# A change to a kernel

A Trainium2 kernel in Tile for eight cores. Each change is traced through the code before it is run; then its result is given, and at the end why.

## The inputs

From the reference program:

~~~python
D_MODEL = 1024
BATCH = 1
SEQ = 512
DEPTH = 1
DEC_BATCH = 1
DEC_SEQ = 512
PAST_LEN = 128
GRID_W = 64
POOL_WINDOWS = (2, 4, 8, 16)
POOL_GROUP = 128
POOL_WIDTH = POOL_GROUP * len(POOL_WINDOWS)
N_HEADS = 8
N_KV_HEADS = 2
HEAD_DIM = 64
Q_WIDTH = N_HEADS * HEAD_DIM
KV_WIDTH = N_KV_HEADS * HEAD_DIM
ROPE_THETA = 10000.0
Q_BLOCK = 128
IN_WIDTH = POOL_WIDTH + Q_WIDTH + 2 * KV_WIDTH + 2 * D_MODEL
N_KEYS = 128
N_EXPERTS = N_KEYS * N_KEYS
PEER_HEADS = 8
PEER_QDIM = 256
PEER_HALF = PEER_QDIM // 2
PEER_TOPK = 16
TOKEN_CHUNK = 128
EPS = 1e-6
kernel_name = "hybrid_pool_gqa_peer_encoder"
_drawn_inputs = setup_float32
def setup_float32(seed: int = 0) -> dict:
    key = jax.random.key(0)
    ks = jax.random.split(key, 17)
    f32 = jnp.float32
    nrm = lambda k, shape: jax.random.normal(k, shape, f32)
    return {
        "x_prompt": nrm(ks[0], (BATCH, SEQ, D_MODEL)),
        "x_sample": nrm(ks[1], (DEC_BATCH, DEC_SEQ, D_MODEL)),
        "g_mix": 1.0 + 0.05 * nrm(ks[2], (DEPTH, D_MODEL)),
        "w_in": nrm(ks[3], (DEPTH, D_MODEL, IN_WIDTH)) * D_MODEL ** -0.5,
        "pool_w": nrm(ks[4], (DEPTH, len(POOL_WINDOWS), POOL_GROUP, POOL_GROUP)) * POOL_GROUP ** -0.5,
        "pool_scale": 1.0 + 0.1 * nrm(ks[5], (DEPTH, POOL_WIDTH)),
        "q_norm": 1.0 + 0.05 * nrm(ks[6], (DEPTH, HEAD_DIM)),
        "k_norm": 1.0 + 0.05 * nrm(ks[7], (DEPTH, HEAD_DIM)),
        "w_pool_out": nrm(ks[8], (DEPTH, POOL_WIDTH, D_MODEL)) * POOL_WIDTH ** -0.5,
        "w_attn_out": nrm(ks[9], (DEPTH, Q_WIDTH, D_MODEL)) * Q_WIDTH ** -0.5,
        "w_out": nrm(ks[10], (DEPTH, D_MODEL, D_MODEL)) * D_MODEL ** -0.5,
        "g_ffn": 1.0 + 0.05 * nrm(ks[11], (DEPTH, D_MODEL)),
        "w_query": nrm(ks[12], (DEPTH, D_MODEL, PEER_HEADS * PEER_QDIM)) * D_MODEL ** -0.5,
        "sub_keys": nrm(ks[13], (DEPTH, PEER_HEADS, 2, N_KEYS, PEER_HALF)) * PEER_HALF ** -0.5,
        "expert_u": nrm(ks[14], (DEPTH, N_EXPERTS, D_MODEL)) * D_MODEL ** -0.5,
        "expert_v": nrm(ks[15], (DEPTH, N_EXPERTS, D_MODEL)) * 0.25,
        "g_final": 1.0 + 0.05 * nrm(ks[16], (D_MODEL,)),
    }
def setup_float32(seed=0):
    import zlib
    import numpy as np
    out = dict(_drawn_inputs(seed))
    spreads = {}
    factors = {'q_norm': 8.0, 'k_norm': 8.0}
    for name, (base, spread) in spreads.items():
        noise = np.random.default_rng([zlib.crc32(name.encode()), seed]).standard_normal(out[name].shape)
        drawn = base * np.exp(spread * noise) if base else spread * noise
        out[name] = __import__('jax').numpy.asarray(drawn.astype(out[name].dtype))
    for name, factor in factors.items():
        out[name] = (out[name] * factor).astype(out[name].dtype)
    return out
def setup_inputs():
    return {k: jnp.asarray(v).astype(jnp.bfloat16) for k, v in setup_float32(0).items()}
~~~

## The kernel

This version passes the check below.

~~~python
import numpy as np
import concourse.bass as bass
from concourse import mybir
from concourse.masks import make_identity
F32 = mybir.dt.float32
BF = mybir.dt.bfloat16
I32 = mybir.dt.int32
A = mybir.AluOpType
ACT = mybir.ActivationFunctionType
AX = mybir.AxisListType
RG = [list(range(8))]
EPS = 1e-6
NEG = -3.0e38
NU = 10
def input_shard_spec():
    c8 = ("core_a", "core_b", "hbm")
    return {"expert_u": (None, c8, None), "expert_v": (None, c8, None)}
def kernel(tc, ins, outs):
    import ml_dtypes
    nc = tc.nc
    pid = nc.sync.partition_id()
    gid = nc.gpsimd.partition_id()
    tid = nc.tensor.partition_id()
    rows = np.repeat(np.arange(8), 64)
    cols = np.tile(np.arange(64), 8)
    inv = 10000.0 ** (-np.arange(16, dtype=np.float64) / 16)
    ar, ac = rows[:, None] * inv, cols[:, None] * inv
    cos = np.concatenate([np.cos(ar), np.cos(ar), np.cos(ac), np.cos(ac)], 1)
    sin = np.concatenate([-np.sin(ar), np.sin(ar), -np.sin(ac), np.sin(ac)], 1)
    rope_np = np.stack([cos, sin], 1).reshape(4, 128, 2, 64).transpose(1, 2, 0, 3).astype(np.float32).copy()
    band = np.zeros((4, 512, 512), np.float64)
    tt = np.arange(512)
    for g, w in enumerate((2, 4, 8, 16)):
        lo = np.clip(tt - w // 2, 0, 512)
        hi = np.clip(tt + w - w // 2, 0, 512)
        for o in range(512):
            band[g, lo[o]:hi[o], o] += 1.0 / (hi[o] - lo[o])
            band[g, o, o] -= 1.0
    band_np = band.reshape(4, 4, 128, 512).transpose(0, 2, 1, 3).reshape(4, 128, 2048).astype(ml_dtypes.bfloat16)
    sel_np = np.zeros((8, 2), np.float32)
    sel_np[np.arange(8), np.arange(8) % 2] = 1.0
    rope_d = nc.inline_tensor(rope_np, name="ropetab")
    band_d = nc.inline_tensor(band_np, name="bandtab")
    sel_d = nc.inline_tensor(sel_np, name="seltab")
    blk_d = nc.inline_tensor(np.kron(np.eye(16), np.ones((4, 4))).astype(np.float32), name="blktab")
    x_in = [ins["x_prompt"], ins["x_sample"]]
    w_in = ins["w_in"][0].rearrange("(k p) c -> p k c", p=128)
    V, S, G, PE, SY = nc.vector, nc.scalar, nc.gpsimd, nc.tensor, nc.sync
    from contextlib import ExitStack
    with ExitStack() as es:
        main = es.enter_context(tc.sbuf_pool(name="main", bufs=1))
        psum = es.enter_context(tc.psum_pool(name="psum", bufs=1))
        def ps(shape, dt=F32, tag="mm", bufs=3):
            return psum.tile(shape, dt, tag=tag, bufs=bufs, name="ps_" + tag)
        def tp(shape, dt=BF):
            return psum.tile(shape, dt, tag="tp", bufs=2, name="ps_tp")
        def slot(tag, shape, name):
            return main.tile(shape, BF, tag=tag, bufs=1, name=name)
        ident = main.tile([128, 128], BF, name="ident")
        make_identity(nc, ident[:])
        iota_k = main.tile([128, 128], I32, name="iota_k")
        G.iota(iota_k[:], [[1, 128]], base=0, channel_multiplier=0)
        mhalf = main.tile([128, 16], F32, name="mhalf")
        G.memset(mhalf[:], -0.5)
        ET = mybir.EngineType
        p1 = tc.sbuf_pool(name="p1", bufs=1)
        P1 = p1.__enter__()
        xo = main.tile([128, 1024], BF, name="xo")
        gs_nat = P1.tile([16, 128], BF, name="gs_nat")
        rope_t = P1.tile([128, 2, 4, 64], F32, name="rope_t")
        gqk = P1.tile([128, 2, 64], BF, name="gqk")
        wraw = P1.tile([128, 8, 320], BF, tag="g5", name="wraw")
        sel = P1.tile([128, 2], F32, name="sel")
        grp = pid // 4
        pg = pid // 2
        xall = slot("sC0", [128, 8, 1024], "xall")
        xn = [xall[:, u, :] for u in range(8)]
        def load_x(u):
            SY.dma_start(out=xn[u], in_=x_in[u // 4][0, (u % 4) * 128:(u % 4 + 1) * 128, :])
        SY.dma_start(out=gs_nat[0:8, :], in_=ins["g_mix"][0].rearrange("(k p) -> k p", p=128))
        SY.dma_start(out=gs_nat[8:16, :], in_=ins["g_ffn"][0].rearrange("(k p) -> k p", p=128))
        load_x(0)
        SY.dma_start(out=wraw[:, :, 0:64], in_=w_in[:, :, bass.ds(pid * 64 + 512, 64)])
        SY.dma_start(out=wraw[:, :, 64:128], in_=w_in[:, :, bass.ds(grp * 64 + 1024, 64)])
        for u in range(1, 5):
            load_x(u)
        SY.dma_start(out=gqk[:, 0, :], in_=ins["q_norm"][0].partition_broadcast(128))
        SY.dma_start(out=gqk[:, 1, :], in_=ins["k_norm"][0].partition_broadcast(128))
        SY.dma_start(out=rope_t[:], in_=rope_d[:])
        load_x(5)
        load_x(6)
        load_x(7)
        SY.dma_start(out=wraw[:, :, 128:192], in_=w_in[:, :, bass.ds(grp * 64 + 1152, 64)])
        SY.dma_start(out=wraw[:, :, 192:320], in_=w_in[:, :, bass.ds(pg * 128, 128)])
        SY.dma_start(out=sel[:], in_=sel_d[bass.ds(pid, 1), :].squeeze(0).partition_broadcast(128))
        SY.dma_start(out=xo[0:64, :], in_=x_in[0][0, bass.ds(pid * 64, 64), :])
        SY.dma_start(out=xo[64:128, :], in_=x_in[1][0, bass.ds(pid * 64, 64), :])
        bandt = P1.tile([128, 4, 512], BF, tag="k4", name="bandt")
        pw = P1.tile([128, 128], BF, name="pw")
        pscb = P1.tile([128, 1], BF, name="pscb")
        wg = []
        for n in range(4):
            t = slot("u%d" % n, [128, 8, 512], "wg")
            SY.dma_start(out=t[:], in_=w_in[:, :, 1280 + n * 512:1280 + (n + 1) * 512])
            wg.append(t)
            if n == 0:
                SY.dma_start(out=bandt[:], in_=band_d[bass.ds(pg, 1)].squeeze(0).rearrange("p (t n) -> p t n", t=4))
                SY.dma_start(out=pw[:], in_=ins["pool_w"][0, bass.ds(pg, 1)].squeeze(0))
                SY.dma_start(out=pscb[:], in_=ins["pool_scale"][0, bass.ds(pg * 128, 128)].unsqueeze(1))
        un = {}
        def load_u(i):
            if i < 6:
                un[i] = unx[:, i, :]
            else:
                t = main.tile([128, 1024], BF, tag="un", bufs=4, name="un")
                un[i] = t[:]
            return SY.dma_start(out=un[i], in_=ins["expert_u"][0, i * 128:(i + 1) * 128, :])
        wap = slot("sA", [128, 8, 1024], "wap")
        SY.dma_start(out=wap[:, 0:4], in_=ins["w_attn_out"][0].rearrange("(g d) n -> d g n", d=128))
        SY.dma_start(out=wap[:, 4:8], in_=ins["w_pool_out"][0].rearrange("(g d) n -> d g n", d=128))
        wout = slot("sB", [128, 8, 1024], "wout")
        wq = []
        wq_v = ins["w_query"][0].rearrange("(k p) c -> p k c", p=128)
        mansched = tc.manual_schedule(engines={ET.PE, ET.DVE, ET.Activation, ET.SP, ET.Pool})
        mansched.__enter__()
        def warm(n):
            while n > 0:
                pt = ps([128, 8, 128], BF, tag="m1")
                for k in range(min(n, 8)):
                    PE.transpose(pt[:, k, :], ident[:], ident[:])
                n -= 8
        warm(16)
        xT = main.tile([128, 8, 1024], BF, tag="x16", name="xT")
        rx = P1.tile([128, 4, 8], F32, name="rx")
        vv = P1.tile([128, 8, 2, 64], BF, tag="sqv", name="vv")
        psel = P1.tile([128, 4, 128], BF, name="psel")
        fl = lambda ap: ap.rearrange("p t c -> p (t c)")
        def x_transpose(u):
            pt = tp([128, 8, 128])
            for k in range(8):
                PE.transpose(pt[:, k, :], xall[:, u, k * 128:(k + 1) * 128], ident[:])
            return pt
        def x_evac(u, pt, eng):
            (V.tensor_copy if eng is V else S.copy)(xT[:, :, u * 128:(u + 1) * 128], pt[:])
        def x_square(u):
            sq = P1.tile([128, 1024], BF, tag="sq", bufs=1, name="sq")
            S.activation(out=sq[:], in_=xn[u], func=ACT.Square, scale=1.0 / 32, accum_out=rx[:, 0, u:u + 1])
        def x_rms():
            G.tensor_tensor(out=rx[:, 2, :], in0=rx[:, 1, :], in1=mhalf[:, 0:8], op=A.pow)
        gcol = main.tile([128, 16], F32, name="gcol")
        whi = P1.tile([128, 8, 320], BF, name="whi")
        wlo = P1.tile([128, 8, 128], BF, tag="wl", name="wlo")
        wf = P1.tile([128, 8, 128], F32, tag="PT2", bufs=2, name="wf")
        tabs = P1.tile([128, 2, 4, 2, 64], F32, name="tabs")
        gf = P1.tile([128, 2, 64], F32, name="gf")
        def zqk(s):
            zq = ps([128, 4, 128], tag="m1")
            yield zq
            for t in range(4):
                u = s * 4 + t
                for k in range(8):
                    PE.matmul(zq[:, t, :], lhsT=xT[:, k, u * 128:(u + 1) * 128], rhs=whi[:, k, 0:128], start=(k == 0), stop=False)
                for k in range(8):
                    PE.matmul(zq[:, t, :], lhsT=xT[:, k, u * 128:(u + 1) * 128], rhs=wlo[:, k, :], start=False, stop=(k == 7))
                yield
        def gated_weights():
            V.tensor_tensor(out=wf[:], in0=wraw[:, :, 0:128], in1=gb(128), op=A.mult)
            V.tensor_copy(whi[:, :, 0:128], wf[:])
            V.tensor_tensor(out=wlo[:], in0=wf[:], in1=whi[:, :, 0:128], op=A.subtract)
        gb = lambda n: gcol[:, 0:8].unsqueeze(2).to_broadcast([128, 8, n])
        pts = {}
        gpt = ps([128, 16], BF, tag="m1")
        PE.transpose(gpt[:], gs_nat[:], ident[0:16, 0:16])
        V.tensor_copy(gcol[:], gpt[:])
        pts[0] = x_transpose(0)
        warm(16)
        x_square(0)
        x_evac(0, pts[0], V)
        gated_weights()
        pts[1] = x_transpose(1)
        warm(3)
        x_evac(1, pts[1], S)
        x_square(1)
        pts[2] = x_transpose(2)
        warm(4)
        x_evac(2, pts[2], V)
        pts[3] = x_transpose(3)
        x_evac(3, pts[3], S)
        S.activation(out=gf[:, 0, :], in_=gqk[:, 0, :], func=ACT.Copy, scale=0.125)
        S.copy(gf[:, 1, :], gqk[:, 1, :])
        x_square(2)
        for cq in range(2):
            G.tensor_tensor(out=tabs[:, 0, :, cq, :], in0=rope_t[:, 0], in1=gf[:, cq, :].unsqueeze(1).to_broadcast([128, 4, 64]), op=A.mult)
            for ab in range(2):
                o = tabs[:, 1, :, cq, :].rearrange("p t (h b d) -> p t h b d", h=2, b=2)[:, :, :, ab, :]
                i0 = rope_t[:, 1].rearrange("p t (h b d) -> p t h b d", h=2, b=2)[:, :, :, ab, :]
                i1 = gf[:, cq, :].rearrange("p (h b d) -> p h b d", h=2, b=2)[:, :, 1 - ab, :].unsqueeze(1).to_broadcast([128, 4, 2, 16])
                G.tensor_tensor(out=o, in0=i0, in1=i1, op=A.mult)
        G.tensor_tensor(out=whi[:, :, 128:320], in0=wraw[:, :, 128:320], in1=gb(192), op=A.mult)
        z0g = zqk(0)
        zq0 = next(z0g)
        next(z0g)
        pts[4] = x_transpose(4)
        x_evac(4, pts[4], V)
        next(z0g)
        pts[5] = x_transpose(5)
        x_evac(5, pts[5], V)
        x_square(3)
        next(z0g)
        pts[6] = x_transpose(6)
        x_evac(6, pts[6], V)
        next(z0g)
        x_square(4)
        V.tensor_scalar(out=rx[:, 1, 0:4], in0=rx[:, 0, 0:4], scalar1=EPS, scalar2=None, op0=A.add)
        pts[7] = x_transpose(7)
        x_evac(7, pts[7], V)
        cats, qkTs = [], []
        def rope_a(s, zq):
            t1 = P1.tile([128, 4, 128], F32, tag="t1", bufs=1, name="t1")
            t2 = P1.tile([128, 4, 128], F32, tag="t2", bufs=1, name="t2")
            t3 = P1.tile([128, 4, 128], F32, tag="xr", bufs=2, name="t3")
            nr = P1.tile([128, 3, 4, 2], F32, tag="nr", bufs=2, name="nr")
            S.activation(out=t3[:], in_=zq[:], func=ACT.Square, scale=0.125)
            V.tensor_tensor(out=t1[:], in0=zq[:], in1=tabs[:, 0].rearrange("p t c d -> p t (c d)"), op=A.mult)
            yield
            V.tensor_reduce(out=nr[:, 0].rearrange("p t c -> p (t c)"), in_=t3[:].rearrange("p t (c d) -> p (t c) d", c=2), axis=AX.X, op=A.add)
            V.scalar_tensor_tensor(out=nr[:, 1], in0=rx[:, 1, s * 4:s * 4 + 4].unsqueeze(2).to_broadcast([128, 4, 2]), scalar=EPS,
                                   in1=nr[:, 0], op0=A.mult, op1=A.add)
            G.tensor_tensor(out=nr[:, 2], in0=nr[:, 1], in1=mhalf[:, 0:8].rearrange("p (t c) -> p t c", c=2), op=A.pow)
            yield
            v5 = lambda ap: ap.rearrange("p t (c b d) -> p (t c) b d", c=4, b=2)
            for ab in range(2):
                V.tensor_tensor(out=v5(t2[:])[:, :, ab, :], in0=v5(zq[:])[:, :, 1 - ab, :],
                                in1=v5(tabs[:, 1].rearrange("p t c d -> p t (c d)"))[:, :, ab, :], op=A.mult)
            V.tensor_tensor(out=t1[:], in0=t1[:], in1=t2[:], op=A.add)
            yield t1, nr
        def rope_n(t1, nr):
            xr = P1.tile([128, 4, 128], F32, tag="xr", bufs=2, name="xr")
            V.tensor_tensor(out=xr[:].rearrange("p t (c d) -> p t c d", c=2), in0=t1[:].rearrange("p t (c d) -> p t c d", c=2),
                            in1=nr[:, 2].unsqueeze(3).to_broadcast([128, 4, 2, 64]), op=A.mult)
            yield
            cat = P1.tile([128, 3, 4, 2, 64], BF, tag="cat", bufs=2, name="cat")
            kx = xr[:, :, 64:128].unsqueeze(2).to_broadcast([128, 4, 2, 64])
            S.copy(cat[:, 1], kx)
            S.copy(cat[:, 0, :, 0, :], xr[:, :, 0:64])
            yield xr, cat, kx
        def rope_b(xr, cat, kx):
            V.tensor_tensor(out=cat[:, 2], in0=kx, in1=cat[:, 1], op=A.subtract)
            V.tensor_tensor(out=cat[:, 0, :, 1, :], in0=xr[:, :, 0:64], in1=cat[:, 0, :, 0, :], op=A.subtract)
        def rope_c(cat, fill=lambda i: None):
            qkT = P1.tile([128, 3, 512], BF, tag="qkT", bufs=2, name="qkT")
            for cq in (1, 2, 0):
                pt = tp([128, 4, 128])
                for t in range(4):
                    PE.transpose(pt[:, t, :], cat[:, cq, t].rearrange("p a d -> p (a d)"), ident[:])
                S.copy(qkT[:, cq, :], fl(pt[:]))
                fill(cq)
            return qkT
        def zv_mm(zv, us):
            for u in us:
                for k in range(8):
                    PE.matmul(zv[:, u, :], lhsT=xT[:, k, u * 128:(u + 1) * 128], rhs=whi[:, k, 128:192], start=(k == 0), stop=(k == 7))
        def zp_mm(zp, ks):
            for k in ks:
                PE.matmul(zp[:], lhsT=whi[:, k, 192:320], rhs=xT[:, k, bass.ds(tid % 2 * 512, 512)], start=(k == 0), stop=(k == 7))
        def zp_copy(zp):
            S.copy(zT[:], zp[:])
        def zp_t():
            pt = tp([128, 4, 128])
            for t in range(4):
                PE.transpose(pt[:, t, :], zT[:, t * 128:(t + 1) * 128], ident[:])
            return pt
        zT = P1.tile([128, 512], BF, tag="mg", bufs=2, name="zT")
        vs = P1.tile([128, 8, 64], BF, tag="vp0", name="vs")
        rsel = P1.tile([128, 2, 4], F32, tag="vp1", name="rsel")
        def zv_evac(zv):
            V.tensor_tensor(out=vs[:], in0=zv[:], in1=rx[:, 2, :].unsqueeze(2).to_broadcast([128, 8, 64]), op=A.mult)
            G.tensor_copy(vv[:], vs[:].unsqueeze(2).to_broadcast([128, 8, 2, 64]))
        def r_select():
            G.tensor_scalar(out=rsel[:, 0], in0=rx[:, 2, 0:4], scalar1=sel[:, 0:1], scalar2=None, op0=A.mult)
            G.tensor_scalar(out=rsel[:, 1], in0=rx[:, 2, 4:8], scalar1=sel[:, 1:2], scalar2=None, op0=A.mult)
            G.tensor_tensor(out=rsel[:, 0], in0=rsel[:, 0], in1=rsel[:, 1], op=A.add)
        def zp_evac(zp):
            for t in range(4):
                S.activation(out=psel[:, t, :], in_=zp[:, t, :], func=ACT.Copy, scale=rsel[:, 0, t:t + 1])
        send = P1.tile([128, 8, 3, 64], BF, name="send")
        PTs, sms, prs = {}, {}, {}
        scs, pts2_ = {}, {}
        def s_mm(s, t):
            sc = scs[s, t] = ps([128, 512])
            PE.matmul(sc[:], lhsT=qkTs[s][:, 0, t * 128:(t + 1) * 128], rhs=qkTs[s][:, 1, :], start=True, stop=False)
            PE.matmul(sc[:], lhsT=qkTs[s][:, 0, t * 128:(t + 1) * 128], rhs=qkTs[s][:, 2, :], start=False, stop=True)
        def s_ex(s, t):
            sc = scs[s, t]
            sm = P1.tile([128, 4], F32, tag="sm", bufs=4, name="sm")
            V.tensor_reduce(out=sm[:, 0:1], in_=sc[:], axis=AX.X, op=A.max, negate=True)
            pr = P1.tile([128, 512], BF, tag="pr", bufs=4, name="pr")
            S.activation(out=pr[:], in_=sc[:], func=ACT.Exp, bias=sm[:, 0:1], accum_out=sm[:, 1:2])
            sms[s, t], prs[s, t] = sm, pr
        def at_s(s, t):
            s_mm(s, t)
            s_ex(s, t)
        def at_n(s, t):
            sm, pr = sms[s, t], prs[s, t]
            V.reciprocal(sm[:, 2:3], sm[:, 1:2])
            V.tensor_scalar(out=pr[:], in0=pr[:], scalar1=sm[:, 2:3], scalar2=None, op0=A.mult)
        def t_tr(s, t):
            if s not in PTs:
                PTs[s] = P1.tile([128, 4, 512], BF, tag="PT2", bufs=2, name="PT")
            pt = pts2_[s, t] = tp([128, 4, 128])
            for kc in range(4):
                PE.transpose(pt[:, kc, :], prs[s, t][:, kc * 128:(kc + 1) * 128], ident[:])
        def t_cp(s, t, eng):
            (S.copy if eng is S else V.tensor_copy)(PTs[s][:, :, t * 128:(t + 1) * 128], pts2_[s, t][:])
        def at_pv(s):
            po = ps([128, 512])
            for kc in range(4):
                PE.matmul(po[:], lhsT=vv[:, s * 4 + kc].rearrange("p a d -> p (a d)"), rhs=PTs[s][:, kc, :], start=(kc == 0), stop=(kc == 3))
            return S.copy(send[:, :, s, :], po[:].rearrange("p (S c) -> p S c", S=8))
        rso = main.tile([128, 4], F32, name="rso")
        xoT = P1.tile([128, 8, 128], BF, tag="wl", name="xoT")
        tg = P1.tile([128, 4, 512], BF, tag="g5", name="tg")
        def own_t():
            for q in range(2):
                G.tensor_tensor(out=xoT[:, :, q * 64:q * 64 + 64], in0=xT[:, :, bass.ds(gid * 64 + q * 512, 64)], in1=gb(64), op=A.mult)
        def own_sq():
            sq = P1.tile([128, 1024], BF, tag="sq", bufs=1, name="sq")
            S.activation(out=sq[:], in_=xo[:], func=ACT.Square, scale=1.0 / 32, accum_out=rso[:, 0:1])
        def own_a():
            V.tensor_scalar(out=rso[:, 1:2], in0=rso[:, 0:1], scalar1=EPS, scalar2=None, op0=A.add)
            G.tensor_tensor(out=rso[:, 2:3], in0=rso[:, 1:2], in1=mhalf[:, 0:1], op=A.pow)
        def own_b():
            V.tensor_scalar(out=rso[:, 3:4], in0=rso[:, 2:3], scalar1=0.5, scalar2=None, op0=A.mult)
        pzs = {}
        def gate_k(n, ks):
            if 0 in ks:
                pzs[n] = ps([128, 512], tag="m1")
            for k in ks:
                PE.matmul(pzs[n][:], lhsT=xoT[:, k, :], rhs=wg[n][:, k, :], start=(k == 0), stop=(k == 7))
        def gate_mm(n, hf):
            gate_k(n, range(4 * hf, 4 * hf + 4))
        def gate_act(n):
            S.activation(out=tg[:, n, :], in_=pzs[n][:], func=ACT.Tanh, scale=rso[:, 3:4])
        z1g = zqk(1)
        zq1 = next(z1g)
        ra0 = rope_a(0, zq0)
        next(ra0)
        for u in range(5, 8):
            x_square(u)
        for _ in range(4):
            next(z1g)
        next(ra0)
        tn0 = next(ra0)
        own_t()
        V.tensor_scalar(out=rx[:, 1, 4:8], in0=rx[:, 0, 4:8], scalar1=EPS, scalar2=None, op0=A.add)
        ra1 = rope_a(1, zq1)
        rn0 = rope_n(*tn0)
        next(rn0)
        next(ra1)
        rc0 = next(rn0)
        zv = ps([128, 8, 64], tag="m1")
        zv_mm(zv, range(8))
        next(ra1)
        rope_b(*rc0)
        tn1 = next(ra1)
        qkTs.append(rope_c(rc0[1], lambda i: gate_k(0, {1: (0, 1), 2: (), 0: (2, 3, 4)}[i])))
        rn1 = rope_n(*tn1)
        next(rn1)
        s_mm(0, 0)
        s_mm(0, 1)
        x_rms()
        r_select()
        own_sq()
        rc1 = next(rn1)
        zp = ps([128, 512], tag="m1")
        zp_mm(zp, range(4))
        s_ex(0, 0)
        s_ex(0, 1)
        own_a()
        rope_b(*rc1)
        at_n(0, 0)
        s_mm(0, 2)
        qkTs.append(rope_c(rc1[1], lambda i: gate_k(0, {1: (), 2: (5, 6, 7), 0: ()}[i])))
        s_ex(0, 2)
        zv_evac(zv)
        s_mm(0, 3)
        t_tr(0, 0)
        at_n(0, 1)
        t_cp(0, 0, V)
        own_b()
        s_ex(0, 3)
        zp_mm(zp, (4, 5))
        t_tr(0, 1)
        at_n(0, 2)
        t_cp(0, 1, S)
        gate_act(0)
        s_mm(1, 0)
        s_ex(1, 0)
        zp_mm(zp, (6, 7))
        zp_copy(zp)
        t_tr(0, 2)
        t_cp(0, 2, V)
        s_mm(1, 1)
        s_ex(1, 1)
        s_mm(1, 2)
        at_n(0, 3)
        zp_evac(zp_t())
        gate_k(1, (0, 1, 2))
        s_ex(1, 2)
        t_tr(0, 3)
        at_n(1, 0)
        t_cp(0, 3, V)
        s_mm(1, 3)
        t_tr(1, 0)
        s_ex(1, 3)
        at_n(1, 1)
        t_cp(1, 0, V)
        at_pv(0)
        t_tr(1, 1)
        t_cp(1, 1, S)
        at_n(1, 2)
        pp = ps([128, 512], tag="m1")
        for t in range(4):
            PE.matmul(pp[:], lhsT=psel[:, t, :], rhs=bandt[:, t, :], start=(t == 0), stop=(t == 3))
        poolT = P1.tile([128, 512], BF, tag="mg", bufs=2, name="poolT")
        t_tr(1, 2)
        at_n(1, 3)
        t_cp(1, 2, V)
        S.copy(poolT[:], pp[:])
        t_tr(1, 3)
        t_cp(1, 3, V)
        psc = P1.tile([128, 1], F32, name="psc")
        V.tensor_copy(psc[:], pscb[:])
        pm = ps([128, 512], tag="m1")
        PE.matmul(pm[:], lhsT=pw[:], rhs=poolT[:], start=True, stop=True)
        sent = at_pv(1)
        V.tensor_scalar(out=send[:, :, 2, :], in0=pm[:].rearrange("p (S c) -> p S c", S=8), scalar1=psc[:], scalar2=None, op0=A.mult)
        recv = P1.tile([128, 8, 3, 64], BF, name="recv")
        with tc.collective(replica_groups=RG, shared_outs=[recv[:]], sems=1) as cc:
            inc = cc.remote_dma_broadcast_einops(recv[:].rearrange("p r j c -> p r (j c)"), send[:].rearrange("p r j c -> p r (j c)"),
                                                 remote_sem=cc.sems[0], rearrange="R p S c -> S p R c")
            cc.wait_inc(cc.sems[0], inc, acquire=[recv[:]])
        gate_k(1, (3, 4, 5, 6, 7))
        gate_act(1)
        for n in (2, 3):
            gate_mm(n, 0)
            gate_mm(n, 1)
            gate_act(n)
        ut = [slot("u%d" % n, [128, 4, 1024], "ut") for n in range(4)]
        def transpose_u(i, eng, tag="m1"):
            u_evac(i, u_tr(i, tag), eng)
        def u_tr(i, tag="m1"):
            pt = ps([128, 8, 128], BF, tag=tag)
            for k in range(8):
                PE.transpose(pt[:, k, :], (unx[:, i, k * 128:(k + 1) * 128] if i < 6 else un[i][:, k * 128:(k + 1) * 128]), ident[:])
            return pt
        def u_evac(i, pt, eng):
            (V.tensor_copy if eng is V else S.copy)(ut[i // 4][:, i % 4, :], pt[:].rearrange("p k j -> p (k j)"))
        unx = main.tile([128, 8, 1024], BF, tag="x16", name="unx")
        for i in range(6):
            load_u(i)
        kn = unx[:, 6:8, :].rearrange("p a (b c) -> p (a b) c", c=256)
        SY.dma_start(out=kn, in_=ins["sub_keys"][0].rearrange("h p (k j) d -> (p k) h (j d)", j=2))
        for i in range(6, 8):
            load_u(i)
        def load_after(ld, ev):
            tc.add_manual_dep(ld.ins, ev.ins.name, mybir.DependencyInfo(mybir.DependencyClass.Sync, mybir.DependencyReason.DATA), reason="after the exchange")
        for k in (0, 4):
            ld = SY.dma_start(out=wout[:, k:k + 4], in_=ins["w_out"][0].rearrange("(k p) n -> p k n", p=128)[:, k:k + 4])
            load_after(ld, sent)
        ra = P1.tile([128, 4, 128], BF, tag="vp0", name="ra")
        rm = P1.tile([128, 4, 128], BF, tag="vp1", name="rm")
        r4 = recv[:].rearrange("p (g b) j c -> p g b (j c)", b=2)
        V.tensor_copy(ra[0:64], r4[0:64, :, 0, 0:128])
        got = V.tensor_copy(ra[64:128], r4[64:128, :, 1, 0:128])
        S.copy(rm[:].rearrange("p g (b c) -> p g b c", b=2), r4[:, :, :, 128:192])
        mT = P1.tile([128, 8, 128], BF, tag="qkT", bufs=2, name="mT")
        x2 = main.tile([128, 1024], F32, name="x2")
        r2 = main.tile([128, 4], F32, name="r2")
        pas, pbs, pts2, mgs = [], [], [], []
        for n in range(2):
            nsl = slice(n * 512, (n + 1) * 512)
            tag = "mm" if n == 0 else "m1"
            pas.append(ps([128, 512], tag=tag))
            pbs.append(ps([128, 512], tag=tag))
            for g in range(4):
                PE.matmul(pas[n][:], lhsT=ra[:, g, :], rhs=wap[:, g, nsl], start=(g == 0), stop=(g == 3))
            for g in range(4):
                PE.matmul(pbs[n][:], lhsT=rm[:, g, :], rhs=wap[:, 4 + g, nsl], start=(g == 0), stop=(g == 3))
            mg = P1.tile([128, 512], BF, tag="mg", bufs=2, name="mg")
            m1 = P1.tile([128, 512], F32, tag="t1", bufs=1, name="m1")
            m2 = P1.tile([128, 512], F32, tag="t2", bufs=1, name="m2")
            V.scalar_tensor_tensor(out=m2[:], in0=tg[:, 2 + n, :], scalar=1.0, in1=pas[n][:], op0=A.add, op1=A.mult)
            V.scalar_tensor_tensor(out=m1[:], in0=tg[:, n, :], scalar=1.0, in1=pbs[n][:], op0=A.add, op1=A.mult)
            V.tensor_tensor(out=mg[:], in0=m1[:], in1=m2[:], op=A.add)
            mgs.append(mg)
        px = [ps([128, 512]), ps([128, 512], tag="m1")]
        def mg_t(n):
            pt = tp([128, 4, 128])
            for k in range(4):
                PE.transpose(pt[:, k, :], mgs[n][:, k * 128:(k + 1) * 128], ident[:])
            S.copy(mT[:, 4 * n:4 * n + 4, :], pt[:])
        def out_mm(m, n):
            for k in range(4 * n, 4 * n + 4):
                PE.matmul(px[m][:], lhsT=mT[:, k, :], rhs=wout[:, k, m * 512:(m + 1) * 512], start=(k == 0), stop=(k == 7))
        mg_t(0)
        out_mm(0, 0)
        mg_t(1)
        out_mm(1, 0)
        out_mm(0, 1)
        out_mm(1, 1)
        for n in range(2):
            nsl = slice(n * 512, (n + 1) * 512)
            V.scalar_tensor_tensor(out=x2[:, nsl], in0=px[n][:], scalar=0.5, in1=xo[:, nsl], op0=A.mult, op1=A.add)
            sq = P1.tile([128, 512], BF, tag="sq", bufs=1, name="sq")
            S.activation(out=sq[:], in_=x2[:, nsl], func=ACT.Square, scale=1.0 / 32, accum_out=r2[:, n:n + 1])
        V.tensor_scalar(out=r2[:, 2:3], in0=r2[:, 0:1], scalar1=r2[:, 1:2], scalar2=EPS, op0=A.add, op1=A.add)
        G.tensor_tensor(out=r2[:, 3:4], in0=r2[:, 2:3], in1=mhalf[:, 0:1], op=A.pow)
        keysT = main.tile([128, 16, 128], BF, tag="ky", name="keysT")
        def keys_t(b):
            pt = ps([128, 8, 128], BF)
            for j in range(8):
                PE.transpose(pt[:, j, :], kn[:, b * 4 + j // 2, (j % 2) * 128:(j % 2 + 1) * 128], ident[:])
            return pt
        def keys_evac(b, pt, engs):
            for j in range(2):
                (S.copy if engs[j] is S else V.tensor_copy)(keysT[:, b * 8:b * 8 + 8, :].rearrange("d (h p) (k j) -> d j h p k", p=2, j=2)[:, j],
                                                            pt[:].rearrange("d (h j) (p k) -> d j h p k", j=2, p=2)[:, j])
        h2T = main.tile([128, 8, 128], BF, name="h2T")
        h2ns = []
        pu = {i: u_tr(i) for i in range(3)}
        u_evac(1, pu[1], V)
        kt0 = keys_t(0)
        kt1 = keys_t(1)
        pu[3] = u_tr(3, "mm")
        u_evac(0, pu[0], S)
        for n in range(2):
            h2n = P1.tile([128, 512], BF, tag="mg", bufs=2, name="h2n")
            normed = V.tensor_scalar(out=h2n[:], in0=x2[:, n * 512:(n + 1) * 512], scalar1=r2[:, 3:4], scalar2=None, op0=A.mult)
            h2ns.append(h2n)
        pts3 = []
        for n in range(2):
            pt = tp([128, 4, 128])
            for k in range(4):
                PE.transpose(pt[:, k, :], h2ns[n][:, k * 128:(k + 1) * 128], ident[:])
            V.tensor_tensor(out=h2T[:, 4 * n:4 * n + 4, :], in0=pt[:], in1=gcol[:, 8 + 4 * n:12 + 4 * n].unsqueeze(2).to_broadcast([128, 4, 128]), op=A.mult)
        pu[4] = u_tr(4)
        pu[5] = u_tr(5)
        u_evac(2, pu[2], S)
        keys_evac(0, kt0, (S, S))
        keys_evac(1, kt1, (V, V))
        u_evac(3, pu[3], S)
        u_evac(4, pu[4], V)
        u_evac(5, pu[5], V)
        for hf in range(2):
            t = slot("sC%d" % hf, [128, 8, 1024], "wq")
            for c in range(2):
                SY.dma_start(out=t[:, :, c * 512:(c + 1) * 512], in_=wq_v[:, :, hf * 1024 + c * 512:hf * 1024 + (c + 1) * 512])
            wq.append(t)
        p1.__exit__(None, None, None)
        h2A = main.tile([128, 8, 8, 128], BF, tag="x16", name="h2A")
        with tc.collective(replica_groups=RG, shared_outs=[h2A[:]], sems=1) as cc:
            inc = cc.remote_dma_broadcast_einops(h2A[:].rearrange("p r k c -> p r (k c)"), h2T[:].rearrange("p k c -> p (k c)"),
                                                 remote_sem=cc.sems[0], repeat="R p c -> S p R c")
            cc.wait_inc(cc.sems[0], inc, acquire=[h2A[:]])
        P3 = es.enter_context(tc.sbuf_pool(name="p3", bufs=1, reuse_waits="tile"))
        qT = P3.tile([128, 16, 128], BF, tag="f4", name="qT")
        qn = P3.tile([128, 16, 128], BF, tag="qn", name="qn")
        sv = P3.tile([128, 16, 16], F32, name="sv")
        def q_mm(b):
            pq = ps([128, 512])
            for k in range(8):
                PE.matmul(pq[:], lhsT=h2T[:, k, :], rhs=wq[b // 2][:, k, (b % 2) * 512:(b % 2 + 1) * 512], start=(k == 0), stop=(k == 7))
            return S.copy(qn[:, b * 4:b * 4 + 4, :].rearrange("p h d -> p (h d)"), pq[:])
        def q_t(b):
            pt = tp([128, 4, 128])
            for j in range(4):
                PE.transpose(pt[:, j, :], qn[:, b * 4 + j, :], ident[:])
            S.copy(qT[:, b * 4:b * 4 + 4, :], pt[:])
        def q_score(b):
            pq = ps([128, 4, 128])
            for j in range(4):
                hp = b * 4 + j
                PE.matmul(pq[:, j, :], lhsT=qT[:, hp, :], rhs=keysT[:, hp, :], start=True, stop=True)
            pk = P3.tile([128, 4, 128], F32, tag="pk", bufs=2, name="pk")
            V.scalar_tensor_tensor(out=pk[:].bitcast(I32), in0=pq[:].bitcast(I32), scalar=-128, in1=iota_k[:].unsqueeze(1).to_broadcast([128, 4, 128]),
                                   op0=A.bitwise_and, op1=A.bitwise_or)
            for j in range(4):
                hp = b * 4 + j
                V.max(out=sv[:, hp, 0:8], in_=pk[:, j, :])
                V.match_replace(out=pk[:, j, :], in_to_replace=sv[:, hp, 0:8], in_values=pk[:, j, :], imm_value=NEG)
                V.max(out=sv[:, hp, 8:16], in_=pk[:, j, :])
        hid = [slot("sA", [128, 16, 512], "hid"), slot("sB", [128, 16, 512], "hid")]
        Gr = [slot("sC%d" % s, [128, 8, 16, 64], "Gr") for s in range(2)]
        def mm1(g):
            i, s = divmod(g, 2)
            if s == 0 and 2 <= i < 10:
                transpose_u(i + 6, S)
            pa = ps([128, 512], tag="m1")
            for k in range(8):
                PE.matmul(pa[:], lhsT=ut[i // 4][:, i % 4, k * 128:(k + 1) * 128], rhs=h2A[:, :, k, s * 64:s * 64 + 64], start=(k == 0), stop=(k == 7))
            S.activation(out=hid[s][:, i, :], in_=pa[:], func=ACT.Gelu)
        q0 = q_mm(0)
        transpose_u(6, V)
        transpose_u(7, V)
        for i in range(8, 16):
            load_after(load_u(i), q0)
        q_mm(1)
        q_t(0)
        q_mm(2)
        q_score(0)
        q_t(1)
        q_mm(3)
        q_score(1)
        q_t(2)
        mm1(0)
        q_score(2)
        q_t(3)
        mm1(1)
        q_score(3)
        mansched.__exit__(None, None, None)
        mansched = tc.manual_schedule(engines={ET.PE, ET.Activation})
        mansched.__enter__()
        for g in range(2, 8):
            mm1(g)
        mm1_next = 10
        svv = sv[:].rearrange("p (h c) a -> p h c a", c=2)
        idx = P3.tile([128, 2, 8, 16], I32, name="idx")
        dd = P3.tile([128, 2, 8, 16], F32, name="dd")
        svc = P3.tile([128, 2, 8, 16], F32, name="svc")
        for c in range(2):
            V.tensor_scalar(out=idx[:, c], in0=svv[:, :, c, :].bitcast(I32), scalar1=127, scalar2=(7 if c == 0 else 0),
                            op0=A.bitwise_and, op1=A.logical_shift_left)
            V.tensor_scalar(out=svc[:, c].bitcast(I32), in0=svv[:, :, c, :].bitcast(I32), scalar1=-128, scalar2=None, op0=A.bitwise_and)
            V.tensor_tensor(out=dd[:, c], in0=svc[:, c], in1=svc[:, c, :, 0:1].to_broadcast([128, 8, 16]), op=A.subtract)
        V.tensor_scalar(out=dd[:, 0], in0=dd[:, 0], scalar1=-1.0, scalar2=None, op0=A.add)
        cand = P3.tile([128, 8, 50], F32, name="cand")
        cij = P3.tile([128, 8, 50], I32, name="cij")
        off = 0
        for a, nb in enumerate([16, 8, 5, 4, 3, 2, 2, 2]):
            V.tensor_tensor(out=cand[:, :, off:off + nb], in0=dd[:, 0, :, a:a + 1].to_broadcast([128, 8, nb]), in1=dd[:, 1, :, 0:nb], op=A.add)
            G.tensor_tensor(out=cij[:, :, off:off + nb], in0=idx[:, 0, :, a:a + 1].to_broadcast([128, 8, nb]), in1=idx[:, 1, :, 0:nb], op=A.add)
            off += nb
        V.tensor_tensor(out=cand[:, :, 42:50], in0=dd[:, 0, :, 8:16], in1=dd[:, 1, :, 0:1].to_broadcast([128, 8, 8]), op=A.add)
        G.tensor_tensor(out=cij[:, :, 42:50], in0=idx[:, 0, :, 8:16], in1=idx[:, 1, :, 0:1].to_broadcast([128, 8, 8]), op=A.add)
        V.scalar_tensor_tensor(out=cand[:].bitcast(I32), in0=cand[:].bitcast(I32), scalar=-16384, in1=cij[:], op0=A.bitwise_and, op1=A.bitwise_or)
        ts = P3.tile([128, 8, 16], F32, name="ts")
        for h in range(8):
            V.max(out=ts[:, h, 0:8], in_=cand[:, h, :])
            V.match_replace(out=cand[:, h, :], in_to_replace=ts[:, h, 0:8], in_values=cand[:, h, :], imm_value=NEG)
            V.max(out=ts[:, h, 8:16], in_=cand[:, h, :])
        ge = P3.tile([128, 8, 16], F32, name="ge")
        one = main.tile([128, 1], F32, name="one")
        G.memset(one[:], 1.0)
        S.activation(out=ge[:], in_=ts[:], func=ACT.Exp, bias=one[:])
        mm1(8)
        mm1(9)
        gz = P3.tile([128, 2, 8], F32, name="gz")
        V.tensor_reduce(out=gz[:, 0, :], in_=ge[:], axis=AX.X, op=A.add)
        V.reciprocal(gz[:, 1, :], gz[:, 0, :])
        gij = P3.tile([128, 3, 128], BF, name="gij")
        V.tensor_tensor(out=gij[:, 2, :].rearrange("p (h k) -> p h k", h=8), in0=ge[:], in1=gz[:, 1, :].unsqueeze(2).to_broadcast([128, 8, 16]), op=A.mult)
        ij = P3.tile([128, 2, 128], I32, name="ij")
        tsi = ts[:].rearrange("p h k -> p (h k)").bitcast(I32)
        V.tensor_scalar(out=ij[:, 0, :], in0=tsi, scalar1=16383, scalar2=7, op0=A.bitwise_and, op1=A.logical_shift_right)
        V.tensor_scalar(out=ij[:, 1, :], in0=tsi, scalar1=127, scalar2=None, op0=A.bitwise_and)
        V.tensor_copy(gij[:, 0:2, :], ij[:])
        pt = tp([128, 3, 128])
        for c in range(3):
            PE.transpose(pt[:, c, :], gij[:, c, :], ident[:])
        gT = P3.tile([128, 3, 128], BF, name="gT")
        V.tensor_copy(gT[:], pt[:])
        NCH = 8
        iot = P3.tile([128, 128, NCH], BF, name="iot")
        G.iota(iot[:], [[1, 128], [0, NCH]], base=0, channel_multiplier=0, allow_small_or_imprecise_dtypes=True)
        Gs = [P3.tile([128, 8, 16, 64], BF, tag="w16b", bufs=2, name="Gs") for _ in range(2)]
        for s in range(2):
            for q in range(64 // NCH):
                c0 = s * 64 + q * NCH
                oab = P3.tile([128, 2, 128, NCH], BF, tag="o4", bufs=2, name="oab")
                oa, ob = oab[:, 0], oab[:, 1]
                bc = lambda x: gT[:, x, c0:c0 + NCH].unsqueeze(1).to_broadcast([128, 128, NCH])
                V.tensor_tensor(out=ob, in0=iot[:], in1=bc(1), op=A.is_equal)
                V.tensor_tensor(out=oa, in0=iot[:], in1=bc(0), op=A.is_equal)
                (G if q % 4 else V).tensor_tensor(out=oa, in0=oa, in1=bc(2), op=A.mult)
                for _ in range(2 if s == 0 and q == 0 else 1):
                    mm1(mm1_next)
                    mm1_next += 1
                for e in range(NCH // 4):
                    pgt = ps([128, 4, 128])
                    for c in range(4):
                        PE.matmul(pgt[:, c, :], lhsT=ob[:, :, e * 4 + c], rhs=oa[:, :, e * 4 + c], start=True, stop=True)
                    dst = Gs[s][:].rearrange("p S i c -> p (S i) c")[:, :, q * NCH + e * 4:q * NCH + e * 4 + 4]
                    src = pgt[:].rearrange("p c i -> p i c")
                    S.copy(dst, src)
            with tc.collective(replica_groups=RG, shared_outs=[Gr[s][:]], sems=1) as cc:
                inc = cc.remote_dma_broadcast_einops(Gr[s][:].rearrange("p r i c -> p r (i c)"), Gs[s][:].rearrange("p r i c -> p r (i c)"),
                                                     remote_sem=cc.sems[0], rearrange="R p S c -> S p R c")
                cc.wait_inc(cc.sems[0], inc, acquire=[Gr[s][:]])
        while mm1_next < 32:
            mm1(mm1_next)
            mm1_next += 1
        mansched.__exit__(None, None, None)
        vt = [slot("u%d" % n, [128, 4, 1024], "vt") for n in range(4)]
        for n in range(4):
            SY.dma_start(out=vt[n][:], in_=ins["expert_v"][0, n * 512:(n + 1) * 512, :].rearrange("(i j) n -> j i n", j=128))
        gfin = P3.tile([128, 1024], BF, name="gfin")
        SY.dma_start(out=gfin[:], in_=ins["g_final"][:].partition_broadcast(128))
        yall = main.tile([128, 8, 1024], BF, tag="x16", name="yall")
        acc = P3.tile([128, 1024], BF, tag="pk", bufs=2, name="acc")
        yn = P3.tile([128, 1024], BF, tag="pk", bufs=2, name="yn")
        x3 = P3.tile([128, 1024], F32, tag="f4", name="x3")
        r3 = P3.tile([128, 4], F32, name="r3")
        epst = P3.tile([128, 2], F32, name="epst")
        G.memset(epst[:, 0:1], EPS)
        accl = main.tile([64, 2, 256], BF, tag="un", bufs=4, name="accl")
        ynl = main.tile([64, 2, 256], BF, tag="un", bufs=4, name="ynl")
        x3l = P3.tile([64, 2, 256], F32, tag="qn", name="x3l")
        x2l = main.tile([64, 2, 256], F32, tag="ky", name="x2l")
        r3l = P3.tile([64, 2, 4], F32, name="r3l")
        gl = P3.tile([64, 256], BF, name="gl")
        for l in range(2):
            SY.dma_start(out=x2l[:, l, :], in_=x2[96 + 16 * l:112 + 16 * l, :])
        SY.dma_start(out=gl[:], in_=ins["g_final"][:].partition_broadcast(16))
        blk = P3.tile([64, 64], F32, name="blk")
        SY.dma_start(out=blk[:], in_=blk_d[:])
        def finish_rows(hs):
            for n in range(2):
                nsl = slice(n * 512, (n + 1) * 512)
                got = V.tensor_tensor(out=x3[hs, nsl], in0=x2[hs, nsl], in1=acc[hs, nsl], op=A.add)
                S.activation(out=yn[hs, nsl], in_=x3[hs, nsl], func=ACT.Square, scale=1.0 / 32, accum_out=r3[hs, n:n + 1])
            V.tensor_scalar(out=r3[hs, 2:3], in0=r3[hs, 0:1], scalar1=r3[hs, 1:2], scalar2=EPS, op0=A.add, op1=A.add)
            G.tensor_tensor(out=r3[hs, 3:4], in0=r3[hs, 2:3], in1=mhalf[hs, 0:1], op=A.pow)
            V.tensor_tensor(out=x3[hs, :], in0=x3[hs, :], in1=gfin[hs, :], op=A.mult)
            yield got
            V.tensor_scalar(out=yn[hs, 0:512], in0=x3[hs, 0:512], scalar1=r3[hs, 3:4], scalar2=None, op0=A.mult)
            S.activation(out=yn[hs, 512:1024], in_=x3[hs, 512:1024], func=ACT.Copy, scale=r3[hs, 3:4])
            yield
        def finish_last(l):
            got = V.tensor_tensor(out=x3l[:, l], in0=x2l[:, l], in1=accl[:, l], op=A.add)
            S.activation(out=ynl[:, l], in_=x3l[:, l], func=ACT.Square, scale=1.0 / 32, accum_out=r3l[:, l, 0:1])
            V.tensor_tensor(out=x3l[:, l], in0=x3l[:, l], in1=gl[:], op=A.mult)
            pr_ = ps([64, 1])
            PE.matmul(pr_[:], lhsT=blk[:], rhs=r3l[:, l, 0:1], start=True, stop=True)
            S.activation(out=r3l[:, l, 3:4], in_=pr_[:], func=ACT.Sqrt, bias=epst[0:64, 0:1])
            V.reciprocal(r3l[:, l, 2:3], r3l[:, l, 3:4])
            V.tensor_scalar(out=ynl[:, l], in0=x3l[:, l], scalar1=r3l[:, l, 2:3], scalar2=None, op0=A.mult)
            return got
        def reduce_last(part, l):
            reduce_rows(part.rearrange("p (b n) -> p b n", b=4), accl[:, l], pat="R (S c) b n -> S (c b) n")
        def share_last(l):
            with tc.collective(replica_groups=RG, shared_outs=[yln[:, l]], sems=1, stream="share") as cc:
                inc = cc.remote_dma_broadcast_einops(yln[:, l], ynl[:, l], remote_sem=cc.sems[0], repeat="R p n -> S p R n")
                cc.wait_inc(cc.sems[0], inc, acquire=[yln[:, l]])
            def store(after):
                st = SY.dma_start(out=outs[1][0].rearrange("(r c) (b n) -> c b r n", r=8, b=4)[32 + 16 * l:48 + 16 * l], in_=yln[:, l])
                if after is not None:
                    tc.add_manual_dep(st.ins, after.ins.name, mybir.DependencyInfo(mybir.DependencyClass.Sync, mybir.DependencyReason.DATA), reason="after the reduction in flight")
            return store
        hgs, parts = {}, {}
        def gated(s, q):
            hv = hid[s][:].rearrange("p i (r c) -> p i r c", r=8)[:, :, :, q * 16:q * 16 + 16]
            gv = Gr[s][:].rearrange("p r i c -> p i r c")[:, :, :, q * 16:q * 16 + 16]
            hg = P3.tile([128, 16, 8, 16], BF, tag="o4", bufs=2, name="hg")
            got = V.tensor_tensor(out=hg[:], in0=hv, in1=gv, op=A.mult)
            hgs[s, q] = hg
            return got
        def mm2(s, q, part, t, rows=None, last=None, last_at=None):
            po = [ps([128, 512], tag="m1"), ps([128, 512])]
            order = [(n, i) for n in range(2) for i in range(16)]
            if (s, q) == (0, 0):
                order = [(n, i) for i0 in (0, 12) for n in range(2) for i in range(i0, 12 if i0 == 0 else 16)]
            got = None
            for n, i in order:
                PE.matmul(po[n][:], lhsT=hgs[s, q][:, i, :, :].rearrange("p r c -> p (r c)"), rhs=vt[i // 4][:, i % 4, n * 512:(n + 1) * 512], start=(i == 0), stop=(i == 15))
                if (n, i) == (0, 15):
                    S.copy(part[:, t, 0:512], po[0][:])
                if (n, i) == (1, last_at):
                    got = last()
            if rows is not None:
                fin = finish_rows(rows)
                got = next(fin)
            if last_at is not None:
                evac = S.copy(part[:, t, 512:1024], po[1][:])
                return evac
            if q == 2 and s == 1:
                S.copy(part[:, t, 512:768], po[1][:, 0:256])
                V.tensor_copy(part[:, t, 768:1024], po[1][:, 256:512])
            else:
                V.tensor_copy(part[:, t, 512:1024], po[1][:])
            if rows is not None:
                next(fin)
            return got
        def reduce_rows(part, dst, pat="R (S c) t n -> S (t c) n"):
            with tc.collective(replica_groups=RG, shared_outs=[dst], shared_ins=[part], sems=1) as cc:
                inc = cc.remote_dma_broadcast_einops(dst, part, remote_sem=cc.sems[0], reduce=pat, op=A.add)
                cc.wait_inc(cc.sems[0], inc, acquire=[dst], acquire_for_writing=[part])
        def share(src, dst, s, c0, cn):
            with tc.collective(replica_groups=RG, shared_outs=[dst], sems=1, stream="share") as cc:
                inc = cc.remote_dma_broadcast_einops(dst, src, remote_sem=cc.sems[0], repeat="R p n -> S p R n")
                cc.wait_inc(cc.sems[0], inc, acquire=[dst])
            def store(after):
                st = SY.dma_start(out=outs[s][0].rearrange("(r c) n -> c r n", r=8)[c0:c0 + cn], in_=dst)
                tc.add_manual_dep(st.ins, after.ins.name, mybir.DependencyInfo(mybir.DependencyClass.Sync, mybir.DependencyReason.DATA), reason="after the reduction in flight")
            return store
        def new_part(nq):
            return P3.tile([128, nq, 1024], BF, tag="w16b", bufs=2, name="part")
        mansched = tc.manual_schedule(engines={ET.PE, ET.DVE, ET.Activation, ET.Pool, ET.SP})
        mansched.__enter__()
        h0, h1 = slice(0, 64), slice(64, 96)
        gated(0, 0)
        gated(0, 1)
        p0 = new_part(4)
        mm2(0, 0, p0, 0)
        g02 = gated(0, 2)
        table = S.activation(out=epst[:, 1:2], in_=epst[:, 0:1], func=ACT.Sqrt)
        load_after(table, g02)
        mm2(0, 1, p0, 1)
        gated(0, 3)
        mm2(0, 2, p0, 2)
        gated(1, 0)
        mm2(0, 3, p0, 3)
        gated(1, 1)
        reduce_rows(p0[:], acc[h0, :])
        p1_ = new_part(2)
        mm2(1, 0, p1_, 0, rows=h0)
        gated(1, 2)
        st0 = share(yn[h0, :], yall[h0], 0, 0, 64)
        mm2(1, 1, p1_, 1)
        reduce_rows(p1_[:], acc[h1, :])
        st0(gated(1, 3))
        y1 = slot("sA", [128, 8, 1024], "y1")
        yln = main.tile([64, 2, 8, 256], BF, tag="sC0", name="yln")
        p2 = new_part(1)
        mm2(1, 2, p2, 0, rows=h1)
        reduce_last(p2[:, 0, :], 0)
        st1 = share(yn[h1, :], y1[h1], 1, 0, 32)
        p3 = new_part(1)
        fl0 = []
        evac = mm2(1, 3, p3, 0, last=lambda: fl0.append(finish_last(0)), last_at=4)
        st1(fl0[0])
        st2 = share_last(0)
        reduce_last(p3[:, 0, :], 1)
        st2(evac)
        finish_last(1)
        share_last(1)(None)
        mansched.__exit__(None, None, None)
~~~

## The check

Each version is built for the chip and then run in the instruction-level simulator with its race detector on. The run must end, and the outputs must be finite and agree with the reference within bounds. A version can fail by a data race, a semaphore race, a deadlock, NaN or inf, wrong values, a read of memory that it has not written, or a refusal by the build. The simulator fills memory that was never written with NaN and refuses most reads of bytes that still belong to an earlier tile. Tile gives a tile its slot at its first write; tiles of one tag take their slots in the order in which the code first writes them, while other ready work may be reordered; a deadlock over slots is found when the kernel is built.

## Change 1, to the kernel above

~~~diff
--- before.py
+++ after.py
@@ -135,8 +135,8 @@
         vv = P1.tile([128, 8, 2, 64], BF, tag="sqv", name="vv")
         psel = P1.tile([128, 4, 128], BF, name="psel")
         fl = lambda ap: ap.rearrange("p t c -> p (t c)")
-        def x_transpose(u):
-            pt = tp([128, 8, 128])
+        def x_transpose(u, tag="tp"):
+            pt = tp([128, 8, 128]) if tag == "tp" else ps([128, 8, 128], BF)
             for k in range(8):
                 PE.transpose(pt[:, k, :], xall[:, u, k * 128:(k + 1) * 128], ident[:])
             return pt
@@ -156,7 +156,7 @@
         def zqk(s):
             zq = ps([128, 4, 128], tag="m1")
             yield zq
-            for t in range(4):
+            for t in (0, 1, 2, 3):
                 u = s * 4 + t
                 for k in range(8):
                     PE.matmul(zq[:, t, :], lhsT=xT[:, k, u * 128:(u + 1) * 128], rhs=whi[:, k, 0:128], start=(k == 0), stop=False)
@@ -196,24 +196,14 @@
                 i0 = rope_t[:, 1].rearrange("p t (h b d) -> p t h b d", h=2, b=2)[:, :, :, ab, :]
                 i1 = gf[:, cq, :].rearrange("p (h b d) -> p h b d", h=2, b=2)[:, :, 1 - ab, :].unsqueeze(1).to_broadcast([128, 4, 2, 16])
                 G.tensor_tensor(out=o, in0=i0, in1=i1, op=A.mult)
-        G.tensor_tensor(out=whi[:, :, 128:320], in0=wraw[:, :, 128:320], in1=gb(192), op=A.mult)
         z0g = zqk(0)
         zq0 = next(z0g)
-        next(z0g)
-        pts[4] = x_transpose(4)
-        x_evac(4, pts[4], V)
-        next(z0g)
-        pts[5] = x_transpose(5)
-        x_evac(5, pts[5], V)
+        for _ in range(4):
+            next(z0g)
         x_square(3)
-        next(z0g)
-        pts[6] = x_transpose(6)
-        x_evac(6, pts[6], V)
-        next(z0g)
-        x_square(4)
         V.tensor_scalar(out=rx[:, 1, 0:4], in0=rx[:, 0, 0:4], scalar1=EPS, scalar2=None, op0=A.add)
-        pts[7] = x_transpose(7)
-        x_evac(7, pts[7], V)
+        for u in range(4, 8):
+            pts[u] = x_transpose(u, "tp" if u < 6 else "mm")
         cats, qkTs = [], []
         def rope_a(s, zq):
             t1 = P1.tile([128, 4, 128], F32, tag="t1", bufs=1, name="t1")
@@ -341,45 +331,54 @@
             gate_k(n, range(4 * hf, 4 * hf + 4))
         def gate_act(n):
             S.activation(out=tg[:, n, :], in_=pzs[n][:], func=ACT.Tanh, scale=rso[:, 3:4])
+        ra0 = rope_a(0, zq0)
+        next(ra0)
+        x_evac(5, pts[5], S)
+        next(ra0)
+        x_evac(4, pts[4], V)
+        tn0 = next(ra0)
+        G.tensor_tensor(out=whi[:, :, 128:320], in0=wraw[:, :, 128:320], in1=gb(192), op=A.mult)
+        x_evac(6, pts[6], V)
         z1g = zqk(1)
         zq1 = next(z1g)
-        ra0 = rope_a(0, zq0)
-        next(ra0)
-        for u in range(5, 8):
-            x_square(u)
         for _ in range(4):
             next(z1g)
-        next(ra0)
-        tn0 = next(ra0)
+        for u in range(4, 6):
+            x_square(u)
+        rn0 = rope_n(*tn0)
+        next(rn0)
+        x_evac(7, pts[7], V)
+        rc0 = next(rn0)
+        x_square(6)
+        x_square(7)
+        rope_b(*rc0)
         own_t()
         V.tensor_scalar(out=rx[:, 1, 4:8], in0=rx[:, 0, 4:8], scalar1=EPS, scalar2=None, op0=A.add)
         ra1 = rope_a(1, zq1)
-        rn0 = rope_n(*tn0)
-        next(rn0)
         next(ra1)
-        rc0 = next(rn0)
         zv = ps([128, 8, 64], tag="m1")
-        zv_mm(zv, range(8))
+        qkTs.append(rope_c(rc0[1], lambda i: zv_mm(zv, {1: range(2), 2: range(2, 4), 0: ()}[i])))
         next(ra1)
-        rope_b(*rc0)
-        tn1 = next(ra1)
-        qkTs.append(rope_c(rc0[1], lambda i: gate_k(0, {1: (0, 1), 2: (), 0: (2, 3, 4)}[i])))
-        rn1 = rope_n(*tn1)
-        next(rn1)
         s_mm(0, 0)
         s_mm(0, 1)
+        tn1 = next(ra1)
+        zv_mm(zv, range(4, 8))
+        rn1 = rope_n(*tn1)
+        s_ex(0, 0)
         x_rms()
+        next(rn1)
         r_select()
-        own_sq()
+        s_mm(0, 2)
+        gate_k(0, (0, 1, 2))
         rc1 = next(rn1)
+        s_ex(0, 1)
         zp = ps([128, 512], tag="m1")
         zp_mm(zp, range(4))
-        s_ex(0, 0)
-        s_ex(0, 1)
+        own_sq()
         own_a()
         rope_b(*rc1)
         at_n(0, 0)
-        s_mm(0, 2)
+        gate_k(0, (3, 4))
         qkTs.append(rope_c(rc1[1], lambda i: gate_k(0, {1: (), 2: (5, 6, 7), 0: ()}[i])))
         s_ex(0, 2)
         zv_evac(zv)
~~~

### Trace

1. Hunks in order.
 - `x_transpose(u, tag="tp")`: the PSUM tile comes from tag `tp` (2 bufs) or tag `mm` (3 bufs), shape [128, 8, 128] BF.
 - `zqk`: `range(4)` becomes `(0, 1, 2, 3)`; PSUM tile on `m1`, reads of `xT`, `whi`, `wlo`.
 - The Pool multiply into `whi[:, :, 128:320]` leaves its early place. Transposes and evacuations of u = 4..6 leave the spaces between the `z0g` trips. `x_square(4)` leaves. All four transposes now follow the `rx` add: u = 4, 5 on `tp`, u = 6, 7 on `mm`.
 - The rope section: `ra0` starts first; `x_evac` of 5, 4, 6, then `zqk(1)`, then squares, `rope_n`, `x_evac(7, pts[7], V)`, `own_t`, `zv`, `s_mm`, `s_ex`, `gate_k`, `own_sq`, all reordered. Buffers: `xT`, `rx`, `xr`, `t1`, `sq`, `wl`, PSUM tags `tp`, `mm`, `m1`.

2. Operand size of the new PSUM tiles. 8 x 128 BF elements are 2048 bytes per partition, one bank. The bank total is unchanged: 3 `mm`, 3 `m1`, 2 `tp`, eight in all. The transposes write bf16 from bf16 input, and the Trainium skill's PSUM page allows a transpose to write its input dtype uncast; unit step and even runs keep each element at its own address. Legal.

3. `for t in (0, 1, 2, 3)` gives the same t values in the same order. No effect.

4. Could `tp` slots close a cycle? First writes run pts 0, 1, 2, 3, 4, 5, then the `rope_c` tiles. With 2 slots, pts 4 needs pts 2 evacuated by V and pts 5 needs pts 3 evacuated by S; both evacuations stand well before. The first `rope_c` tiles need pts 4 and 5 freed, by `x_evac(5, pts[5], S)` and `x_evac(4, pts[4], V)`, both earlier on their queues. Closes.

5. Could `mm` slots close a cycle? First writes: pts 6, pts 7, sc(0,0), sc(0,1), sc(0,2), sc(0,3). sc(0,1) needs `x_evac(6)`, sc(0,2) needs `x_evac(7)`, sc(0,3) needs `s_ex(0, 0)`. All three come before the `s_mm` that needs them, in code order. The evacuations on V wait on PE transposes already issued. Closes.

6. `m1`: after the warm tiles come zq0, zq1, zv, pzs[0], zp. pzs[0] needs zq0 freed; its last reads are the `t2` products in the third `next(ra0)`, long before `gate_k(0, (0, 1, 2))`. zp needs zq1 freed; its last reads are in `tn1 = next(ra1)`, before `zp_mm(zp, range(4))`. Closes.

7. Who writes each part of `xT` before `zqk(1)` reads it? The generator body is `yield zq`, then for each t: sixteen matmuls with `lhsT=xT[:, k, u * 128:(u + 1) * 128]`, u = s * 4 + t, then `yield`. For s = 1:
 - `zq1 = next(z1g)` only makes the tile.
 - trip 1 of `for _ in range(4): next(z1g)`: t = 0, u = 4, columns 512:640. Writer `x_evac(4, pts[4], V)`, above. Covered.
 - trip 2: u = 5, columns 640:768. Writer `x_evac(5, pts[5], S)`, above. Covered.
 - trip 3: u = 6, columns 768:896. Writer `x_evac(6, pts[6], V)`, the line before `z1g = zqk(1)`. Covered.
 - trip 4: t = 3, u = 7, columns 896:1024. The only writer is `x_evac(7, pts[7], V)`.
 In the changed text that evacuation stands after the four trips, after `x_square(4)`, `x_square(5)` and the first `next(rn0)`.

8. Does some generator delay hide this, so that the u = 7 matmuls are emitted later? There are five `next` calls on `z1g`: one to reach `yield zq`, four to run t = 0..3. The fourth loop trip resumes after the t = 2 yield, emits all sixteen u = 7 matmuls and stops at the t = 3 yield. They are emitted before the evacuation. No delay.

9. Does Tile reorder the two? Dependencies are recorded from the accesses as the instructions are traced. The matmul comes first, so the recorded edge is write-after-read: `x_evac(7)` waits for the matmuls. PE and DVE are both in `manual_schedule`, so each keeps its code order too. `pts[7]` itself is filled by the PE transposes earlier, but it is PSUM and not `xT`. The matmuls have no producer for columns 896:1024.

10. What lies in those bytes? `xT` is the first tile of tag `x16` in `main`, bufs 1; `unx`, `h2A` and `yall` come later in the code. No earlier tile of the slot wrote them, and no other line writes `xT[:, :, 896:1024]`. They were never written, and the simulator holds NaN there. Sixteen matmuls take it into `zq1[:, 3, :]`, which rope would carry into q and k of sample rows 384:512. The read comes before any such spread.

11. Could the moved evacuation turn this into a race or a hang instead? The write-after-read edge orders the pair, so no race. The u = 7 matmuls wait on nothing from V after that point: `whi` and `wlo` come from `gated_weights`, and the zq1 slot comes from released warm tiles. No hang.

12. Other reads of late `xT`: `own_t` reads `xT[:, :, bass.ds(gid * 64 + q * 512, 64)]`, after `x_evac(7)`. `zv_mm(zv, range(4, 8))` and `zp_mm` are later still. `zv_mm` inside `rope_c` covers u = 0..3, and the rest follow: all eight once. The Pool multiply into `whi[:, :, 128:320]` precedes each `zv_mm`. Closes.

13. `rx`: the add over `rx[:, 0, 4:8]` follows `x_square` of 4, 5, 6 and 7; the add over 0:4 follows `x_square(3)`. `x_rms` follows both. `r_select` follows `x_rms`. Closes.

14. SBUF tags. `xr` first writes: t3 of ra0, xr of rn0, t3 of ra1, xr of rn1; t3 of ra0 is read by its reduce before t3 of ra1 needs the slot. `t1` of ra1 follows the first `next(rn0)`, the last read of t1 of ra0. `wl`: `xoT` in `own_t` follows the last `wlo` read, in `zqk(1)`. `own_a` follows `own_sq`. Closes.

15. Weighing. Slot orders, shapes and statistics hold. One fault is certain on every schedule: trip 4 of `z1g` reads `xT[:, k, 896:1024]` before `x_evac(7, pts[7], V)` writes it. It is a missing producer, not an unordered pair. NaN in the outputs would be its consequence, so the first failure is expected to be the read of memory never written.

Verdict before the run: it reads memory that it has not written, or goes out of bounds (chance of passing: 2 in 100).

### Result

The version read memory that it had not written, or went out of bounds.

~~~text
concourse.bass_interp.WorkerFailure: Worker process crashed during simulation: 1 (exit code 1), 2 (exit code 1), 3 (exit code 1), 4 (exit code 1), 5 (exit code 1), 6 (exit code 1), 7 (exit code 1), 8 (exit code 1)
Worker 1 raised RuntimeError: Attempt to read data for sbuf tensor xT_183 (id: 25) accessed memory that's uninitialized
(The other workers' errors are in this exception's `raised`, and on stderr.)
~~~

## Trying a fix

Step 7 already found this fault. The message's "xT_183" is the tile `xT`; the uninitialized part is columns 896:1024, read by the fourth trip of `z1g` at u = 7. All eight workers exited alike. Only `x_evac(7, pts[7], V)` is misplaced, so it moves above the trips.

~~~diff
--- before.py
+++ after.py
@@ -340,4 +340,5 @@
         G.tensor_tensor(out=whi[:, :, 128:320], in0=wraw[:, :, 128:320], in1=gb(192), op=A.mult)
         x_evac(6, pts[6], V)
+        x_evac(7, pts[7], V)
         z1g = zqk(1)
         zq1 = next(z1g)
@@ -348,5 +349,4 @@
         rn0 = rope_n(*tn0)
         next(rn0)
-        x_evac(7, pts[7], V)
         rc0 = next(rn0)
         x_square(6)
~~~

All four evacuations now precede `z1g`, so every column that `zqk(1)` reads has a writer. The moved copy waits only for transposes already on the PE queue, and it frees its `mm` bank before `s_mm(0, 2)` as before. No tile or byte is added. Recounting the `m1`, `tp`, `xr` and `wl` slots and the eight `gate_k` and `zv_mm` indices shows no cycle or omission. A hidden second fault remains the small risk. Chance of passing: 93 in 100.

The patched version passed the check.

The run confirms that, with `x_evac(7, pts[7], V)` above the trips, the build, the detector and the values all pass, so the check finds no second fault; the patched version was not run on a chip. The patch cures the fault. It gives up one part of the change: the multiply in the first `next(rn0)` now stands behind that copy on the DVE queue.

## Why change 1 failed

The rule that decides the case is in the code and the message: a read needs its write earlier in the traced code. Tile orders a later write behind the read and gives the read no data. Before the change, `x_evac(7, pts[7], V)` stood before `z1g = zqk(1)`, which protected the trips. A chip would be harmed too, by the code: the matmuls would take leftover SBUF bytes into q, k of sample rows 384:512 (not run).

The trace in hindsight. Step 7 decided it, by pairing each trip with its writing line; steps 8 to 10 closed the generator, reordering and earlier-tile doubts, and the message on `xT` agrees. Step 6 holds where it says of zq1 that "its last reads are in `tn1 = next(ra1)`, before `zp_mm(zp, range(4))`": the code has that order. Step 12's "all eight once" recounts to 2 + 2 + 4 = 8. Step 14's `xr` order, t3, xr, t3, xr, holds. The slot findings of steps 4 to 6 fit the patched version, which passes: its moved copy frees the bank of `pts[7]` still earlier than `s_mm(0, 2)` needs.

To carry over. When a generator's trips are moved relative to the copies that feed them, pair each trip's column block with its writing line, and check that the last trip does not run ahead of the last copy.
